# Start of the trunk kernel reworked: packed meta-token load, finer input loads, PE warm-up, and key/value preparation moved into the first query projection

A Trainium2 kernel in Tile, reviewed for correctness before it was run.

## The reference

~~~python
import jax
import jax.numpy as jnp
from jax import lax
import numpy as np
D_MODEL = 2048
BATCH = 1
SEQ = 256
DEPTH = 2
N_META = 16
EPS = 1e-6
NEG = -1e30
ATT_BLOCK = 128
SWA_HEADS = 16
SWA_KV_HEADS = 4
SWA_HEAD_DIM = 64
SWA_WINDOW = 128
MLA_HEADS = 16
MLA_Q_RANK = 512
MLA_KV_RANK = 256
MLA_NOPE_DIM = 64
MLA_ROPE_DIM = 32
MLA_V_DIM = 64
ROPE_THETA = 10000.0
REC_EXPAND = 128
REC_HEADS = D_MODEL // REC_EXPAND
REC_VDIM = D_MODEL // REC_HEADS
REC_CHUNK = 64
D_FF = 5632
CONV_WIDTH = 3
N_ATT_LAYERS = (DEPTH + 1) // 2
N_REC_LAYERS = DEPTH // 2
SWA_Q = SWA_HEADS * SWA_HEAD_DIM
SWA_KV = SWA_KV_HEADS * SWA_HEAD_DIM
ATT_IN = SWA_Q + 2 * SWA_KV + MLA_Q_RANK + MLA_KV_RANK + MLA_ROPE_DIM
ATT_OUT = SWA_Q + MLA_HEADS * MLA_V_DIM
REC_K = REC_HEADS * REC_EXPAND
REC_V = REC_HEADS * REC_VDIM
REC_IN = 2 * REC_K + 2 * REC_V
kernel_name = 'hybrid_swa_mla_hgrn2_convffn_meta'
def rms_norm(x, g):
    xf = x.astype(jnp.float32)
    y = xf * lax.rsqrt(jnp.mean(xf * xf, axis=-1, keepdims=True) + EPS)
    return (y * g.astype(jnp.float32)).astype(x.dtype)
def pad_front(a, block):
    pad = (-N_META) % block
    widths = [(0, 0), (pad, 0)] + [(0, 0)] * (a.ndim - 2)
    return jnp.pad(a, widths), pad
def apply_rope(x, cos, sin):
    x1, x2 = jnp.split(x.astype(jnp.float32), 2, axis=-1)
    shape = (cos.shape[0],) + (1,) * (x.ndim - 3) + (cos.shape[1],)
    c, s = cos.reshape(shape), sin.reshape(shape)
    return jnp.concatenate([x1 * c - x2 * s, x2 * c + x1 * s], axis=-1).astype(x.dtype)
def sliding_window_sink_attention(q, k, v, sinks):
    B = q.shape[0]
    G = SWA_HEADS // SWA_KV_HEADS
    blk = ATT_BLOCK
    qp, pad = pad_front(q, blk)
    kp, _ = pad_front(k, blk)
    vp, _ = pad_front(v, blk)
    T = qp.shape[1]
    NB = T // blk
    qb = qp.reshape(B, NB, blk, SWA_KV_HEADS, G, SWA_HEAD_DIM)
    def band(a):
        ab = a.reshape(B, NB, blk, SWA_KV_HEADS, SWA_HEAD_DIM)
        prev = jnp.concatenate([jnp.zeros_like(ab[:, :1]), ab[:, :-1]], axis=1)
        return jnp.concatenate([prev, ab], axis=2)
    kb, vb = band(kp), band(vp)
    s = jnp.einsum('bnqkgd,bnskd->bnkgqs', qb, kb, preferred_element_type=jnp.float32) * (SWA_HEAD_DIM ** -0.5)
    qi = jnp.arange(blk)[:, None]
    kj = jnp.arange(2 * blk)[None, :]
    rel = qi + blk - kj
    in_window = (rel >= 0) & (rel < SWA_WINDOW)
    key_pos = jnp.arange(NB)[:, None] * blk + jnp.arange(2 * blk)[None, :] - blk
    key_ok = key_pos >= pad
    mask = in_window[None] & key_ok[:, None, :]
    s = jnp.where(mask[None, :, None, None], s, NEG)
    sink = sinks.astype(jnp.float32).reshape(SWA_KV_HEADS, G)[None, None, :, :, None, None]
    m = jnp.maximum(jnp.max(s, axis=-1, keepdims=True), sink)
    p = jnp.exp(s - m)
    p = p / (jnp.sum(p, axis=-1, keepdims=True) + jnp.exp(sink - m))
    o = jnp.einsum('bnkgqs,bnskd->bnqkgd', p.astype(vb.dtype), vb)
    return o.reshape(B, T, SWA_Q)[:, pad:]
def latent_attention(c_q, c_kv, k_rope, q_norm, w_uq, kv_norm, w_ukv, cos, sin):
    B, L = c_q.shape[:2]
    blk = ATT_BLOCK
    q = (rms_norm(c_q, q_norm) @ w_uq).reshape(B, L, MLA_HEADS, MLA_NOPE_DIM + MLA_ROPE_DIM)
    q_nope = q[..., :MLA_NOPE_DIM]
    q_rope = apply_rope(q[..., MLA_NOPE_DIM:], cos, sin)
    kv = (rms_norm(c_kv, kv_norm) @ w_ukv).reshape(B, L, MLA_HEADS, MLA_NOPE_DIM + MLA_V_DIM)
    k_nope = kv[..., :MLA_NOPE_DIM]
    v = kv[..., MLA_NOPE_DIM:]
    k_rope = apply_rope(k_rope, cos, sin)
    q_nope, pad = pad_front(q_nope, blk)
    q_rope, _ = pad_front(q_rope, blk)
    k_nope, _ = pad_front(k_nope, blk)
    k_rope, _ = pad_front(k_rope, blk)
    v, _ = pad_front(v, blk)
    T = q_nope.shape[1]
    NB = T // blk
    scale = (MLA_NOPE_DIM + MLA_ROPE_DIM) ** -0.5
    key_pos = jnp.arange(T)
    def query_block(args):
        qn, qr, n = args
        s = (jnp.einsum('bqhd,bshd->bhqs', qn, k_nope, preferred_element_type=jnp.float32)
             + jnp.einsum('bqhd,bsd->bhqs', qr, k_rope, preferred_element_type=jnp.float32)) * scale
        q_pos = n * blk + jnp.arange(blk)
        mask = (key_pos[None, :] <= q_pos[:, None]) & (key_pos[None, :] >= pad)
        p = jax.nn.softmax(jnp.where(mask, s, NEG), axis=-1)
        return jnp.einsum('bhqs,bshd->bqhd', p.astype(v.dtype), v)
    qn_b = q_nope.reshape(B, NB, blk, MLA_HEADS, MLA_NOPE_DIM).transpose(1, 0, 2, 3, 4)
    qr_b = q_rope.reshape(B, NB, blk, MLA_HEADS, MLA_ROPE_DIM).transpose(1, 0, 2, 3, 4)
    o = lax.map(query_block, (qn_b, qr_b, jnp.arange(NB)))
    return o.transpose(1, 0, 2, 3, 4).reshape(B, T, MLA_HEADS * MLA_V_DIM)[:, pad:]
def attention_mixer(h, w_in, sinks, q_norm, w_uq, kv_norm, w_ukv, w_out, cos, sin):
    B, L, _ = h.shape
    z = h @ w_in
    cuts = [SWA_Q, SWA_Q + SWA_KV, SWA_Q + 2 * SWA_KV, SWA_Q + 2 * SWA_KV + MLA_Q_RANK,
            SWA_Q + 2 * SWA_KV + MLA_Q_RANK + MLA_KV_RANK]
    q_a, k_a, v_a, c_q, c_kv, k_r = jnp.split(z, cuts, axis=-1)
    o_a = sliding_window_sink_attention(
        q_a.reshape(B, L, SWA_HEADS, SWA_HEAD_DIM),
        k_a.reshape(B, L, SWA_KV_HEADS, SWA_HEAD_DIM),
        v_a.reshape(B, L, SWA_KV_HEADS, SWA_HEAD_DIM), sinks)
    o_b = latent_attention(c_q, c_kv, k_r, q_norm, w_uq, kv_norm, w_ukv, cos, sin)
    return jnp.concatenate([o_a, o_b], axis=-1) @ w_out
def hgrn2_mixer(h, w_in, lower_bound, out_norm, w_out):
    B, L, _ = h.shape
    z = h @ w_in
    q, f, i, g = jnp.split(z, [REC_K, 2 * REC_K, 2 * REC_K + REC_V], axis=-1)
    lb = lower_bound.astype(jnp.float32)
    log_f = jnp.logaddexp(jnp.log(lb), jnp.log1p(-lb) + jax.nn.log_sigmoid(f.astype(jnp.float32)))
    k = 1.0 - jnp.exp(log_f)
    q = jax.nn.silu(q.astype(jnp.float32))
    def heads(a, d):
        return a.reshape(B, L, REC_HEADS, d)
    qp, pad = pad_front(heads(q, REC_EXPAND), REC_CHUNK)
    kp, _ = pad_front(heads(k, REC_EXPAND), REC_CHUNK)
    gp, _ = pad_front(heads(log_f, REC_EXPAND), REC_CHUNK)
    vp, _ = pad_front(heads(i.astype(jnp.float32), REC_VDIM), REC_CHUNK)
    T = qp.shape[1]
    NC = T // REC_CHUNK
    def to_chunks(a):
        return a.reshape(B, NC, REC_CHUNK, REC_HEADS, a.shape[-1]).transpose(1, 0, 3, 2, 4)
    causal = jnp.tril(jnp.ones((REC_CHUNK, REC_CHUNK), dtype=bool))[:, :, None]
    def chunk_step(S, inp):
        qc, kc, vc, gc = inp
        b = jnp.cumsum(gc, axis=2)
        o_inter = jnp.einsum('bhtk,bhkv->bhtv', qc * jnp.exp(b), S)
        diff = b[:, :, :, None, :] - b[:, :, None, :, :]
        decay = jnp.exp(jnp.where(causal, diff, -jnp.inf))
        att = jnp.einsum('bhtk,bhtsk,bhsk->bhts', qc, decay, kc)
        o = o_inter + jnp.einsum('bhts,bhsv->bhtv', att, vc)
        b_last = b[:, :, -1:, :]
        S = (jnp.exp(b_last[:, :, 0, :])[..., None] * S
             + jnp.einsum('bhsk,bhsv->bhkv', kc * jnp.exp(b_last - b), vc))
        return S, o
    S0 = jnp.zeros((B, REC_HEADS, REC_EXPAND, REC_VDIM), jnp.float32)
    _, o = lax.scan(chunk_step, S0, (to_chunks(qp), to_chunks(kp), to_chunks(vp), to_chunks(gp)))
    o = o.transpose(1, 0, 3, 2, 4).reshape(B, T, REC_HEADS, REC_VDIM)[:, pad:]
    o = rms_norm(o, out_norm) * jax.nn.silu(heads(g.astype(jnp.float32), REC_VDIM))
    return o.reshape(B, L, REC_V).astype(h.dtype) @ w_out
def conv_ffn(h, w_up, w_gate, conv_w, conv_b, w_down):
    u = h @ w_up
    a = h @ w_gate
    a = lax.conv_general_dilated(
        a, conv_w[:, None, :], window_strides=(1,), padding=[(CONV_WIDTH - 1, 0)],
        dimension_numbers=('NWC', 'WIO', 'NWC'), feature_group_count=D_FF) + conv_b
    return (jax.nn.silu(a) * u) @ w_down
def setup_inputs(seed: int = 0) -> dict:
    key = jax.random.key(seed)
    ks = jax.random.split(key, 24)
    f32 = jnp.float32
    def w(k, shape, fan_in):
        return jax.random.normal(k, shape, f32) * (fan_in ** -0.5)
    def gain(k, shape):
        return 1.0 + 0.02 * jax.random.normal(k, shape, f32)
    NA, NR = N_ATT_LAYERS, N_REC_LAYERS
    return {
        'x': jax.random.normal(ks[0], (BATCH, SEQ, D_MODEL), f32),
        'meta_tokens': jax.random.normal(ks[1], (N_META, D_MODEL), f32),
        'mix_norm': gain(ks[2], (DEPTH, D_MODEL)),
        'ffn_norm': gain(ks[3], (DEPTH, D_MODEL)),
        'final_norm': gain(ks[4], (D_MODEL,)),
        'att_w_in': w(ks[5], (NA, D_MODEL, ATT_IN), D_MODEL),
        'att_sinks': 0.5 * jax.random.normal(ks[6], (NA, SWA_HEADS), f32),
        'mla_q_norm': gain(ks[7], (NA, MLA_Q_RANK)),
        'mla_w_uq': w(ks[8], (NA, MLA_Q_RANK, MLA_HEADS * (MLA_NOPE_DIM + MLA_ROPE_DIM)), MLA_Q_RANK),
        'mla_kv_norm': gain(ks[9], (NA, MLA_KV_RANK)),
        'mla_w_ukv': w(ks[10], (NA, MLA_KV_RANK, MLA_HEADS * (MLA_NOPE_DIM + MLA_V_DIM)), MLA_KV_RANK),
        'att_w_out': w(ks[11], (NA, ATT_OUT, D_MODEL), ATT_OUT),
        'rec_w_in': w(ks[12], (NR, D_MODEL, REC_IN), D_MODEL),
        'rec_lower_bounds': jax.random.normal(ks[13], (NR, REC_K), f32),
        'rec_out_norm': gain(ks[14], (NR, REC_VDIM)),
        'rec_w_out': w(ks[15], (NR, REC_V, D_MODEL), REC_V),
        'ffn_w_up': w(ks[16], (DEPTH, D_MODEL, D_FF), D_MODEL),
        'ffn_w_gate': w(ks[17], (DEPTH, D_MODEL, D_FF), D_MODEL),
        'ffn_conv_w': w(ks[18], (DEPTH, CONV_WIDTH, D_FF), CONV_WIDTH),
        'ffn_conv_b': 0.01 * jax.random.normal(ks[19], (DEPTH, D_FF), f32),
        'ffn_w_down': w(ks[20], (DEPTH, D_FF, D_MODEL), D_FF),
    }
def reference(x, meta_tokens, mix_norm, ffn_norm, final_norm, att_w_in, att_sinks, mla_q_norm,
              mla_w_uq, mla_kv_norm, mla_w_ukv, att_w_out, rec_w_in, rec_lower_bounds, rec_out_norm,
              rec_w_out, ffn_w_up, ffn_w_gate, ffn_conv_w, ffn_conv_b, ffn_w_down):
    B = x.shape[0]
    meta = jnp.broadcast_to(meta_tokens[None].astype(x.dtype), (B, N_META, D_MODEL))
    hs = jnp.concatenate([meta, x], axis=1)
    L = hs.shape[1]
    half = MLA_ROPE_DIM // 2
    inv_freq = ROPE_THETA ** (-2.0 * jnp.arange(half, dtype=jnp.float32) / MLA_ROPE_DIM)
    ang = jnp.arange(L).astype(jnp.float32)[:, None] * inv_freq[None, :]
    cos, sin = jnp.cos(ang), jnp.sin(ang)
    sm = jax.nn.softmax(rec_lower_bounds.astype(jnp.float32), axis=0)
    lower = jnp.cumsum(sm.at[0].set(0.0), axis=0)
    for layer in range(DEPTH):
        h = rms_norm(hs, mix_norm[layer])
        if layer % 2 == 0:
            a = layer // 2
            hs = hs + attention_mixer(h, att_w_in[a], att_sinks[a], mla_q_norm[a], mla_w_uq[a],
                                      mla_kv_norm[a], mla_w_ukv[a], att_w_out[a], cos, sin)
        else:
            r = layer // 2
            hs = hs + hgrn2_mixer(h, rec_w_in[r], lower[r], rec_out_norm[r], rec_w_out[r])
        h = rms_norm(hs, ffn_norm[layer])
        hs = hs + conv_ffn(h, ffn_w_up[layer], ffn_w_gate[layer], ffn_conv_w[layer],
                           ffn_conv_b[layer], ffn_w_down[layer])
    return rms_norm(hs, final_norm)[:, N_META:]
_drawn_inputs = setup_inputs
def setup_inputs(seed=0):
    import zlib
    import numpy as np
    out = dict(_drawn_inputs(seed))
    spreads = {}
    factors = {'mix_norm': 3.524,
     'final_norm': 8.204,
     'att_sinks': 64.0,
     'mla_q_norm': 8.0,
     'mla_kv_norm': 8.0,
     'rec_out_norm': 18.172,
     'ffn_conv_b': 39.971,
     'ffn_norm': 8.0}
    for name, (base, spread) in spreads.items():
        noise = np.random.default_rng([zlib.crc32(name.encode()), seed]).standard_normal(out[name].shape)
        drawn = base * np.exp(spread * noise) if base else spread * noise
        out[name] = jnp.asarray(drawn.astype(out[name].dtype))
    for name, factor in factors.items():
        out[name] = (out[name] * factor).astype(out[name].dtype)
    return out
~~~

## The kernel before

This version passed the check below.

Parts that the change does not touch are left out, as marked.

~~~python
from contextlib import ExitStack
from itertools import chain
import concourse.bass as bass
import concourse.tile as tile
from concourse import mybir
from concourse._compat import with_exitstack
F = mybir.dt.float32
R = mybir.dt.float32r
U8 = mybir.dt.uint8
AF = mybir.ActivationFunctionType
OP = mybir.AluOpType
PSUM = bass.MemoryType.PSUM
P = 128
D = 2048
NK = D // P
NM = 16
T = 272
FF = 5632
EPS = 1e-6
NEG = -1e30
KP = 4
CW = 256
@with_exitstack
def trunk_kernel(ctx, tc, x, meta_tokens, mix_norm, ffn_norm, final_norm, att_w_in, att_sinks,
# ... lines 25 to 27 left out
    V, S, G, PE = nc.vector, nc.scalar, nc.gpsimd, nc.tensor
    const = ctx.enter_context(tc.tile_pool(name="const", bufs=1))
    raws = ctx.enter_context(tc.tile_pool(name="raws", bufs=3))
    his = ctx.enter_context(tc.tile_pool(name="his", bufs=4))
    los = ctx.enter_context(tc.tile_pool(name="los", bufs=4))
    nrm = ctx.enter_context(tc.tile_pool(name="nrm", bufs=1))
    psm = ctx.enter_context(tc.tile_pool(name="psm", bufs=4, space=PSUM))
    psa = ctx.enter_context(tc.tile_pool(name="psa", bufs=1, space=PSUM))
    def exp_ln_tables(after=None):
        if after is None:
            return S.preload_act_table_set("natural_log_exp_and_others")
# ... lines 39 to 42 left out
    ident = const.tile([P, P], F, name="ident")
# ... lines 44 to 46 left out
    ones = const.tile([P, P], F, name="ones")
    G.memset(ones, 1.0)
    epsc = const.tile([P, 1], F, name="epsc")
    G.memset(epsc, EPS)
    hs = const.tile([P, NK, T], F, name="hs")
    xs = const.tile([P, NK, 2, T], R, name="xs")
    xh, xl = xs[:, :, 0, :], xs[:, :, 1, :]
    gains = const.tile([P, 71], F, name="gains")
    MIX, QN, KVN, RON, FFN = 0, 32, 36, 38, 39
    convs = const.tile([P, 2, 4, 44], F, name="convs")
    later = []
    def load_vectors(pool, rows, n, at_once=False):
        base = rows[0][1]
        g_n = pool.tile([n, P], F, name=f"g_n{base}")
# ... lines 61 to 64 left out
        def turn():
            pg = psm.tile([P, n], F, name="mm")
# ... lines 67 to 69 left out
    def load_convs(pool):
        c_n = pool.tile([88, 2, 2, P], F, name="c_n")
# ... lines 72 to 75 left out
        def turn():
            pc = psm.tile([P, 4, 88], F, name="mm")
# ... lines 78 to 80 left out
        return turn
    def spread(steps):
        for _ in steps:
            if later:
                later.pop(0)()
            yield
    turns_of = [0, 0]
    def fetch(w, k0, nk, c0, ncols=CW):
        raw = raws.tile([P, nk, ncols], F, name="raw")
        nc.sync.dma_start(raw, w[k0 * P:(k0 + nk) * P, c0:c0 + ncols].rearrange("(k p) c -> p k c", p=P))
        return raw
    def split(raw):
        hi = his.tile(list(raw.shape), R, name="hi")
        lo = los.tile(list(raw.shape), R, name="lo")
        S.copy(hi, raw)
        V.tensor_sub(lo, raw, hi.bitcast(F))
        return hi, lo
    def piece(w, k0, nk, c0, ncols=CW):
        return split(fetch(w, k0, nk, c0, ncols))
    def mm3(ps, wh, wl, mh, ml, start, stop):
        PE.matmul(ps, wh, mh, start=start, stop=False)
        PE.matmul(ps, wh, ml, start=False, stop=False)
        PE.matmul(ps, wl, mh, start=False, stop=stop)
    def stream(ps, w, c0, k0, nk, mov, n):
        per = CW // P
        for a in range(0, nk, KP):
            b = min(KP, nk - a)
            ws = [piece(w, k0 + a, b, c0 + c * CW) for c in range(len(ps) // per)]
            for k in range(b):
                mh, ml = mov(a + k)
                for o, p in enumerate(ps):
                    hi, lo = ws[o // per]
                    cs = slice((o % per) * P, (o % per + 1) * P)
                    mm3(p[:, :n], hi[:, k, cs], lo[:, k, cs], mh, ml, a + k == 0, a + k == nk - 1)
                yield
    def banks(n=2):
        return [psm.tile([P, T], F, name="mm") for _ in range(n)]
    def project(w, c0, k0, nk, mov, n):
        ps = banks()
        for _ in stream(ps, w, c0, k0, nk, mov, n):
            pass
        return ps
    def weave(main, filler):
        for n in main:
            for _ in range(n):
                next(filler, None)
    def drain(gen):
        for _ in gen:
            pass
    def movx(t0):
        return lambda k: (xh[:, k, t0:T], xl[:, k, t0:T])
    acc = nrm.tile([P, T], F, name="acc")
    def prep_hi(i, gcol, t0=0):
        S.activation(xh[:, i, t0:], hs[:, i, t0:], AF.Copy, scale=gains[:, gcol + i:gcol + i + 1])
    def prep_lo(i, gcol, t0=0):
        g = gains[:, gcol + i:gcol + i + 1]
        V.scalar_tensor_tensor(xl[:, i, t0:], hs[:, i, t0:], g, xh[:, i, t0:].bitcast(F), op0=OP.mult,
                               op1=OP.subtract)
    def prep(i, gcol, t0=0, adder=V):
        prep_hi(i, gcol, t0)
        prep_lo(i, gcol, t0)
        squares(hs[:, i, t0:], i == 0, t0, None, adder)
    def squares(src, first, t0=0, a=None, adder=V):
        a = acc if a is None else a
        n = src.shape[-1]
        if first:
            S.activation(a[:, t0:t0 + n], src, AF.Square)
            return
        sq = nrm.tile([P, T], F, name="sq", bufs=2)
        S.activation(sq[:, :n], src, AF.Square)
        adder.tensor_add(a[:, t0:t0 + n], a[:, t0:t0 + n], sq[:, :n])
    def rstd_of(dim, t0=0, a=None, name="rstd"):
        a = acc if a is None else a
        n = T - t0
        ps = psa.tile([P, T], F, name="s", bufs=2)
        PE.matmul(ps[:, :n], ones, a[:, t0:], start=True, stop=True)
        v = nrm.tile([P, T], F, name="nv")
        V.tensor_scalar(v[:, :n], ps[:, :n], 1.0 / dim, EPS, op0=OP.mult, op1=OP.add)
        y = nrm.tile([P, T], F, name=name)
        S.activation(y[:, t0:], v[:, :n], AF.Ln)
        S.activation(y[:, t0:], y[:, t0:], AF.Exp, scale=-0.5)
        w = nrm.tile([P, T], F, name="nw")
# ... lines 163 to 165 left out
        V.tensor_mul(y[:, t0:], y[:, t0:], w[:, :n])
        return y
    with tc.tile_pool(name="start", bufs=1) as st:
        m_n = st.tile([NM, D], F, name="m_n")
        x_n = st.tile([P, 2, D], F, name="x_n")
        def load(c):
            cs = slice(c * 512, (c + 1) * 512)
            for b in range(2):
                nc.sync.dma_start(x_n[:, b, cs], x[0, b * P:(b + 1) * P, cs])
        turn_mix = load_vectors(st, [(mix_norm.rearrange("l (k p) -> (l k) p", p=P), MIX, 32)], 32, True)
        nc.scalar.dma_start(m_n, meta_tokens)
        ps_kv = banks(4)
        cuts = [0, 1, 2, *range(4, NK, 2)]
        parts = {}
        def fetch_kv(k):
            n = min([c for c in cuts if c > k] + [NK]) - k
            parts[k] = fetch(att_w_in[0], k, n, 1024, 512)
        halves = {}
        def highs(k):
            halves[k] = his.tile(list(parts[k].shape), R, name="hi")
            S.copy(halves[k], parts[k])
        def lows(k):
            lo = los.tile(list(parts[k].shape), R, name="lo")
            V.tensor_sub(lo, parts[k], halves[k].bitcast(F))
            parts[k] = halves[k], lo
        def multiply(k):
            k0 = max(c for c in cuts if c <= k)
            hi, lo = parts[k0]
            for o, p in enumerate(ps_kv):
                cs = slice(o * P, (o + 1) * P)
                mm3(p, hi[:, k - k0, cs], lo[:, k - k0, cs], xh[:, k, :], xl[:, k, :], k == 0, k == NK - 1)
        load(0)
        for k in cuts[:3]:
            fetch_kv(k)
        load(1)
        E = mybir.EngineType
        with tc.manual_schedule(engines={E.PE, E.DVE, E.Activation}):
            turn_mix()
            for i in range(NK + 3):
                if i < NK:
                    cs = slice(i * P, (i + 1) * P)
                    ps = psa.tile([P, T], F, name="t", bufs=2)
                    PE.transpose(ps[:, 0:NM], m_n[:, cs], ident[:NM, :NM])
                    PE.transpose(ps[:, NM:NM + P], x_n[:, 0, cs], ident)
                    PE.transpose(ps[:, NM + P:], x_n[:, 1, cs], ident)
                    V.tensor_copy(hs[:, i, :], ps)
                    prep_hi(i, MIX)
                if 0 < i <= NK:
                    prep_lo(i - 1, MIX)
                    squares(hs[:, i - 1, :], i == 1, 0, None, G)
                if i - 1 in halves:
                    lows(i - 1)
                if i in parts:
                    highs(i)
                    more = [c for c in cuts if c not in parts]
                    if more:
                        fetch_kv(more[0])
                if i in (3, 7):
                    load(i // 4 + 2)
                if i >= 3:
                    multiply(i - 3)
    def attention():
        rs = rstd_of(D)
        w_in, w_uq, w_ukv, w_out = att_w_in[0], mla_w_uq[0], mla_w_ukv[0], att_w_out[0]
        with tc.tile_pool(name="att", bufs=1, reuse_waits="tile") as at:
            m_swa = at.tile([P, 3, P], F, name="m_swa")
# ... lines 232 to 237 left out
            m_q2 = at.tile([P, 2, P], F, name="m_q2")
# ... lines 239 to 241 left out
            m_m3 = at.tile([P, T], F, name="m_m3")
            m_s3 = at.tile([P, 144], F, name="m_s3")
            def last_masks():
                keys, rel, tok = [at.tile([P, 384], F, name="sc", bufs=3) for _ in range(3)]
                G.iota(tok[:, :P].rearrange("p (a b) -> p a b", b=32), pattern=[[0, 4], [1, 32]], base=240,
                       channel_multiplier=0, allow_small_or_imprecise_dtypes=True)
                tokc = at.tile([P, 2], F, name="mx", bufs=4)[:, 0:1]
                V.scalar_tensor_tensor(tok[:, P:2 * P], ident, 1.0, tok[:, :P], op0=OP.mult, op1=OP.mult,
                                       accum_out=tokc)
                G.iota(keys[:, :T], pattern=[[1, T]], base=0, channel_multiplier=0,
                       allow_small_or_imprecise_dtypes=True)
                V.tensor_scalar(rel[:, :T], keys[:, :T], tokc, None, op0=OP.subtract)
                V.tensor_scalar(m_m3, rel[:, :T], 0.0, NEG, op0=OP.is_gt, op1=OP.mult)
                V.tensor_scalar(m_s3, rel[:, P:T], -127.0, NEG, op0=OP.is_lt, op1=OP.mult)
                V.tensor_add(m_s3, m_s3, m_m3[:, P:])
            sink = at.tile([P, 16], F, name="sink")
            nsink = at.tile([P, 16], F, name="nsink")
            sink3 = at.tile([P, 4], F, name="sink3")
            nsink3 = at.tile([P, 4], F, name="nsink3")
            oh = at.tile([P, 8, T], R, name="oh")
            ol = at.tile([P, 8, T], R, name="ol")
            qh = at.tile([P, 4, T], R, name="qh")
            ql = at.tile([P, 4, T], R, name="ql")
            ckv = at.tile([P, 2, T], F, name="ckv")
            kvh = at.tile([P, 2, 384], R, name="kvh")
            kvl = at.tile([P, 2, 384], R, name="kvl")
            cs = at.tile([P, 2, T], F, name="cs")
            swap = [(i + 16) % 32 for i in range(32)]
            kr = at.tile([P, 2, T], F, name="kr")
            qacc = at.tile([P, T], F, name="qacc")
            kvacc = at.tile([P, T], F, name="kvacc")
            G.memset(kvh[:, :, T:].bitcast(F), 0.0)
            G.memset(kvl[:, :, T:].bitcast(F), 0.0)
            def softmax(ps, n1, n2, mask, scale, snk, nsnk, sc=None):
                n = n1 + n2
                if sc is None:
                    sc = at.tile([P, 384], F, name="sc", bufs=3)
                mx = at.tile([P, 2], F, name="mx", bufs=4)
                parts = [(0, n1), (n1, n)] if n2 else [(0, n1)]
                c = len(parts)
                for q, (a, b) in enumerate(parts):
                    m = mask[q] if isinstance(mask, tuple) else mask[:, a:b]
                    V.tensor_tensor_reduce(sc[:, a:b], ps[:, a:b], m, scale=1.0, scalar=-3e38,
                                           op0=OP.add, op1=OP.max, accum_out=mx[:, q:q + 1])
                nm = at.tile([P, 2], F, name="nm", bufs=4)
                if nsnk is not None:
                    V.tensor_scalar(nm[:, :c], mx[:, :c], -scale, nsnk, op0=OP.mult, op1=OP.min)
                else:
                    V.tensor_scalar(nm[:, :c], mx[:, :c], -scale, None, op0=OP.mult)
                sm = at.tile([P, 2], F, name="sm", bufs=4)
                for q, (a, b) in enumerate(parts):
                    S.activation(sc[:, a:b], sc[:, a:b], AF.Exp, scale=scale, bias=nm[:, q:q + 1],
                                 accum_out=sm[:, q:q + 1])
                if snk is not None:
                    es = at.tile([P, 2], F, name="es", bufs=4)
                    S.activation(es[:, :c], nm[:, :c], AF.Exp, bias=snk)
                    V.tensor_add(sm[:, :c], sm[:, :c], es[:, :c])
                ri = at.tile([P, 2], F, name="ri", bufs=4)
                V.reciprocal(ri[:, :c], sm[:, :c])
                for q, (a, b) in enumerate(parts):
                    V.tensor_scalar(sc[:, a:b], sc[:, a:b], ri[:, q:q + 1], None, op0=OP.mult)
                return sc
            def out_split(ps, h_ap, l_ap):
                S.copy(h_ap, ps)
                V.tensor_sub(l_ap, ps, h_ap.bitcast(F))
            def out_part(k0, nk, xs, g):
                ps = banks()
                yield from stream(ps, w_out, g * CW, k0, nk, xs, T)
                for o in range(2):
                    V.tensor_add(hs[:, 2 * g + o, :], hs[:, 2 * g + o, :], ps[o])
            halves = [out_part(0, 8, lambda k: (oh[:, k, :], ol[:, k, :]), g) for g in range(8)]
            quarters = [out_part(8, 4, lambda k: (xh[:, 8 + k, :], xl[:, 8 + k, :]), g) for g in range(8)]
            with tc.tile_pool(name="swa", bufs=1, reuse_waits="tile") as sw:
                ks = sw.tile([P, 2, 4, T], R, name="ks")
                vz = sw.tile([P, 3, 4, 2, P], F, name="vz")
                G.memset(vz, 0.0)
                p3 = [sw.tile([P, 256], F, name=f"p3_{i}") for i in range(2)]
                for i in range(2):
                    G.memset(p3[i], 0.0)
                vt = [at.tile([P, 384], F, name="sc", bufs=3) for _ in range(2)]
                for o in range(2):
                    G.memset(vt[o][:, T:], 0.0)
                    V.tensor_mul(vt[o][:, :T], ps_kv[2 + o], rs)
                for o in range(2):
                    kf = at.tile([P, T], F, name="cq", bufs=2)
                    V.tensor_mul(kf, ps_kv[o], rs)
                    for jh in range(2):
                        a = slice(jh * 64, jh * 64 + 64)
                        j = 2 * o + jh
                        S.copy(ks[a, 0, j, :], kf[a])
                        G.tensor_sub(ks[a, 1, j, :], kf[a], ks[a, 0, j, :].bitcast(F))
                for p in range(2):
                    a, b = slice(p * 64, p * 64 + 64), slice(64 - p * 64, 128 - p * 64)
                    nc.gpsimd.dma_start(ks[b, :, p::2, :], ks[a, :, p::2, :])
                def values():
                    for o in range(2):
                        pt = psa.tile([P, 3, P], F, name="t", bufs=2)
                        for k in range(3):
                            PE.transpose(pt[:, k, :], vt[o][:, k * P:(k + 1) * P], ident)
                        for p in range(2):
                            S.copy(vz[:, :, 2 * o:2 * o + 2, p, p * 64:p * 64 + 64],
                                   pt.rearrange("q k (j d) -> q k j d", d=64))
                scale = 64.0 ** -0.5
                qas = {}
                cqs = []
                lasts = {}
                def queries(j, ps=None):
                    ps = ps or banks()
                    yield from stream(ps, w_in, j * CW, 0, NK, movx(0), T)
                    qas[j] = qa = sw.tile([P, 4, T], R, name="qa", bufs=2)
                    for o in range(2):
                        qf = at.tile([P, T], F, name="cq", bufs=2)
                        V.tensor_mul(qf, ps[o], rs)
                        for p in range(2):
                            a, b = slice(p * 64, p * 64 + 64), slice(64 - p * 64, 128 - p * 64)
                            S.copy(qa[a, 2 * o + p, :], qf[a])
                            V.tensor_sub(qa[b, 2 * o + p, :], qf[a], qa[a, 2 * o + p, :].bitcast(F))
                    lasts[j] = sw.tile([P, 4, 32], R, name="qlast", bufs=2)
                    S.copy(lasts[j], qa[:, :, 240:].bitcast(F))
                turn_norms = load_vectors(sw, [(mla_q_norm.rearrange("l (k p) -> (l k) p", p=P), QN, 4),
                                               (mla_kv_norm.rearrange("l (k p) -> (l k) p", p=P), KVN, 2),
                                               (rec_out_norm, RON, 1)], 7)
                later.extend([
                    lambda: nc.sync.dma_start(sink, bass.AP(tensor=att_sinks.tensor, offset=att_sinks.offset,
                                                            ap=[[0, P], [1, 16]])),
                    *[lambda r=r: nc.sync.dma_start(sink3[32 * r:32 * (r + 1), :],
                                                    bass.AP(tensor=att_sinks.tensor, offset=att_sinks.offset + r,
                                                            ap=[[0, 32], [4, 4]])) for r in range(4)],
                    lambda: nc.sync.dma_start(cs, rope.rearrange("i p t -> p i t"))])
                turns = [load_vectors(sw, [(ffn_norm.rearrange("l (k p) -> (l k) p", p=P), FFN, 32)], 32),
                         load_convs(sw)]
                def turned():
                    for t in turns:
                        t()
                        yield
                def swa(j):
                    qa = qas[j]
                    pt_s = at.tile([P, 4, 416], F, name="pt_s", bufs=2)
                    p3t = sw.tile([P, 4, 16], F, name="p3t", bufs=2)
                    es = {}
                    def product(ps, q, j, a, b):
                        PE.matmul(ps, q, ks[:, 0, j, a:b], start=True, stop=False)
                        PE.matmul(ps, q, ks[:, 1, j, a:b], start=False, stop=True)
                    def scores(i):
                        h = 4 * j + i
                        ss = psa.tile([P, 384], F, name="s", bufs=2)
                        product(ss[:, :P], qa[:, i, :P], j, 0, P)
                        product(ss[:, P:], qa[:, i, P:256], j, 0, 256)
                        es[i] = softmax(ss, P, 256, m_swa.rearrange("p a b -> p (a b)"), scale,
                                        sink[:, h:h + 1], nsink[:, h:h + 1])
                    yield 3 if j else 6
                    s3 = psa.tile([P, 144], F, name="s", bufs=2)
                    product(s3, lasts[j].rearrange("p h t -> p (h t)"), j, P, T)
                    e3 = softmax(s3, 144, 0, m_s3, scale, sink3[:, j:j + 1], nsink3[:, j:j + 1], p3[j % 2])
                    scores(0)
                    yield 4
                    for i in range(4):
                        if i < 3:
                            scores(i + 1)
                            yield 2
                        if i == 0:
                            t3 = psa.tile([P, 2, P], F, name="t", bufs=2)
                            for k in range(2):
                                PE.transpose(t3[:, k, :], e3[:, k * P:(k + 1) * P], ident)
                            t3v = t3.rearrange("q k (h t) -> q k h t", t=32)[:, :, :, 16:]
                            S.copy(pt_s[:, :, 400:], t3v[:, 0])
                            S.copy(p3t, t3v[:, 1])
                        tt = psa.tile([P, 384], F, name="t", bufs=2)
                        for k in range(3):
                            PE.transpose(tt[:, k * P:(k + 1) * P], es[i][:, k * P:(k + 1) * P], ident)
                        S.copy(pt_s[:, i, 0:256], tt[:, 0:256])
                        V.tensor_copy(pt_s[:, i, 272:400], tt[:, 256:384])
                        yield 3
                        it, p = i // 2, i % 2
                        if p == 1:
                            po = psm.tile([P, T], F, name="mm")
                            for pp in range(2):
                                hh = 2 * it + pp
                                PE.matmul(po[:, 0:256], vz[:, 0, j, pp, :], pt_s[:, hh, 0:256],
                                          start=(pp == 0), stop=False, skip_group_check=True)
                                PE.matmul(po[:, P:T], vz[:, 1, j, pp, :], pt_s[:, hh, 272:416],
                                          start=False, stop=False, skip_group_check=True)
                                PE.matmul(po[:, 256:T], vz[:, 2, j, pp, :], p3t[:, hh, :],
                                          start=False, stop=(pp == 1), skip_group_check=True)
                            out_split(po, oh[:, 2 * j + it, :], ol[:, 2 * j + it, :])
                def latent_q(g):
                    ps = banks()
                    yield from stream(ps, w_in, 1536 + g * CW, 0, NK, movx(0), T)
                    for o in range(2):
                        cq = at.tile([P, T], F, name="cq", bufs=2) if g else ckv[:, o, :]
                        cqs.append(cq)
                        V.tensor_mul(cq, ps[o], rs)
                        squares(cq, g + o == 0, 0, qacc)
                def latent_q_norm():
                    rq = rstd_of(512, 0, qacc, "rq")
                    for c, cq in enumerate(cqs):
                        V.scalar_tensor_tensor(cq, cq, gains[:, QN + c:QN + c + 1], rq, op0=OP.mult, op1=OP.mult)
                        S.copy(qh[:, c, :], cq)
                        V.tensor_sub(ql[:, c, :], cq, qh[:, c, :].bitcast(F))
                def latent_kv():
                    ps = banks()
                    for n, _ in enumerate(stream(ps, w_in, 2048, 0, NK, movx(0), T)):
                        if n == 3:
                            latent_q_norm()
                        yield
                    for o in range(2):
                        V.tensor_mul(ckv[:, o, :], ps[o], rs)
                        squares(ckv[:, o, :], o == 0, 0, kvacc)
                def latent_kv_norm():
                    rkv = rstd_of(256, 0, kvacc, "rkv")
                    for o in range(2):
                        V.scalar_tensor_tensor(ckv[:, o, :], ckv[:, o, :], gains[:, KVN + o:KVN + o + 1],
# ... lines 454 to 456 left out
                def rotary():
                    pr = psm.tile([P, T], F, name="mm")
                    for a in range(0, NK, 8):
                        raw = raws.tile([P, 8, 32], F, name="raw")
                        nc.sync.dma_start(raw, w_in[a * P:(a + 8) * P, 2304:2336].rearrange("(k p) c -> p k c", p=P))
                        wr = his.tile([P, 8, P], R, name="hi")
# ... lines 463 to 465 left out
                        for k in range(8):
                            for n, m in enumerate((xh, xl)):
                                PE.matmul(pr, wr[:, k, :], m[:, a + k, :], start=(a + k + n == 0),
                                          stop=(a + k == NK - 1 and n == 1))
                            if k % 2:
                                yield
                        if a == 0:
                            latent_kv_norm()
                    S.copy(kr[0:32, 0, :], pr[32:64])
                    V.tensor_add(kr[0:32, 0, :], kr[0:32, 0, :], pr[0:32])
                    V.tensor_mul(kr[0:32, 0, :], kr[0:32, 0, :], rs[0:32])
                    V.stream_shuffle(kr[0:32, 1, :], kr[0:32, 0, :], swap)
                    for i in range(2):
                        V.tensor_mul(kr[0:32, i, :], kr[0:32, i, :], cs[0:32, i, :])
                    V.tensor_add(kr[0:32, 0, :], kr[0:32, 0, :], kr[0:32, 1, :])
                drain(spread(queries(0, [psa.tile([P, T], F, name="t", bufs=2) for _ in range(2)])))
                for a, b in ((sink, nsink), (sink3, nsink3)):
                    V.tensor_scalar(b, a, -1.0, None, op0=OP.mult)
                values()
                turn_norms()
                last_masks()
                turns_of[:] = [0, 2]
                filler = chain(queries(1), latent_q(0), queries(2), turned(), queries(3), latent_q(1), latent_kv(),
                               rotary())
                for j in range(4):
                    while j not in qas:
                        next(filler)
                    weave(swa(j), filler)
                for _ in filler:
                    next(halves[0], None)
            with tc.tile_pool(name="mla", bufs=1, reuse_waits="tile") as ml:
                q3 = [ml.tile([P, 4, P], F, name="mq3")] * 2
                p3 = [ml.tile([P, 384], F, name="mp3")] * 2
                km = [ml.tile([P, 4, T], F, name=f"km{i}") for i in range(2)]
                vz = [ml.tile([P, 3, 4, P], F, name=f"mvz_{i}") for i in range(2)]
# ... lines 501 to 507 left out
                def heads(g):
                    b = g % 2
                    qms[g] = qm = ml.tile([P, 4, T], F, name="qm", bufs=2)
                    ps = banks(3 if g else 2)
                    if not g:
                        ps.append(psa.tile([P, T], F, name="t", bufs=2))
                    for a in range(0, 4, 2):
                        raw = raws.tile([P, 2, 384], F, name="raw")
                        nc.sync.dma_start(raw, w_uq[a * P:(a + 2) * P, 384 * g:384 * (g + 1)]
                                          .rearrange("(k p) c -> p k c", p=P))
                        hi = his.tile([P, 2, 384], R, name="hi")
                        lo = los.tile([P, 2, 384], R, name="lo")
                        rv = raw.rearrange("p k (h c) -> p k h c", c=96)
                        for d0, n in ((0, 64), (64, 32)):
                            d = slice(4 * d0, 4 * (d0 + n))
                            hv = hi[:, :, d].rearrange("p k (h c) -> p k h c", c=n)
                            S.copy(hv, rv[:, :, :, d0:d0 + n])
                            V.tensor_sub(lo[:, :, d].rearrange("p k (h c) -> p k h c", c=n), rv[:, :, :, d0:d0 + n],
                                         hv.bitcast(F))
                        for k in range(2):
                            for o in range(3):
                                d = slice(o * P, (o + 1) * P)
                                mm3(ps[o], hi[:, k, d], lo[:, k, d], qh[:, a + k, :], ql[:, a + k, :],
                                    a + k == 0, a + k == 3)
                            yield
                    for i in range(4):
                        a = slice(64 * (i % 2), 64 * (i % 2) + 64)
                        S.copy(qm[0:64, i, :], ps[i // 2][a])
                    t1 = ml.tile([P, T], F, name="t1")
                    t2 = ml.tile([P, T], F, name="t2")
                    V.stream_shuffle(t2, ps[2], swap)
                    V.tensor_mul(t1, ps[2], cs[:, 0, :])
                    V.tensor_mul(t2, t2, cs[:, 1, :])
                    V.tensor_add(t1, t1, t2)
                    for i in range(4):
                        S.copy(qm[64:96, i, :], t1[32 * i:32 * i + 32])
                    raw = raws.tile([P, 2, 512], F, name="raw")
                    nc.sync.dma_start(raw, w_ukv[:, 512 * g:512 * (g + 1)].rearrange("(k p) c -> p k c", p=P))
                    hi = his.tile([P, 2, 2, 256], R, name="hi")
                    lo = los.tile([P, 2, 2, 256], R, name="lo")
# ... lines 548 to 553 left out
                    for o in range(2):
                        for k in range(2):
                            mm3(ps[o], hi[:, k, 0, o * P:(o + 1) * P], lo[:, k, 0, o * P:(o + 1) * P],
                                kvh[:, k, :T], kvl[:, k, :T], k == 0, k == 1)
                        yield
                    for o in range(2):
                        S.copy(km[b][0:64, 2 * o, :], ps[o][0:64])
                        S.copy(km[b][0:64, 2 * o + 1, :], ps[o][64:])
                    for t in range(3):
                        ps = psm.tile([P, CW], F, name="mm")
                        ts_ = slice(t * P, (t + 1) * P)
                        for k in range(2):
                            PE.matmul(ps, kvh[:, k, ts_], hi[:, k, 1, :], start=(k == 0), stop=False)
                            PE.matmul(ps, kvh[:, k, ts_], lo[:, k, 1, :], start=False, stop=False)
                            PE.matmul(ps, kvl[:, k, ts_], hi[:, k, 1, :], start=False, stop=(k == 1))
                        for p in range(2):
                            S.copy(vz[b][:, t, p::2, p * 64:p * 64 + 64],
                                   ps.rearrange("q (i p d) -> q i p d", p=2, d=64)[:, :, p, :])
                        yield
                def mla(g):
                    b = g % 2
                    qm = qms[g]
                    pt_s = at.tile([P, 4, 416], F, name="pt_s", bufs=2)
                    p3t = ml.tile([P, 4, 16], F, name="mp3t", bufs=2)
                    es = {}
                    def scores(i):
                        ss = psa.tile([P, 384], F, name="s", bufs=2)
# ... lines 581 to 587 left out
                    s3 = psa.tile([P, T], F, name="s", bufs=2)
# ... lines 589 to 593 left out
                    for i in range(4):
# ... lines 595 to 597 left out
                        if i == 0:
                            t3 = psa.tile([P, 3, P], F, name="t", bufs=2)
# ... lines 600 to 604 left out
                        tt = psa.tile([P, 384], F, name="t", bufs=2)
# ... lines 606 to 610 left out
                        if i % 2:
                            po = psm.tile([P, T], F, name="mm")
# ... lines 613 to 639 left out
    def ffn(l, t_a, t_u, t_x):
# ... lines 641 to 643 left out
        with tc.tile_pool(name=f"ffn{l}", bufs=2) as fp:
            for f0, nf in ((0, 12), (12, 12), (24, 12), (36, 8)):
                hh = fp.tile([P, 12, T], R, name="hh", bufs=1)
                hl = fp.tile([P, 12, T], R, name="hl", bufs=1)
                for f in range(0, nf, 2):
# ... lines 649 to 653 left out
                    for o in range(2):
                        ft = f0 + f + o
                        cw = [convs[:, l, w, ft:ft + 1] for w in range(4)]
                        a = fp.tile([P, T + 2], F, name="a")
# ... lines 658 to 660 left out
                        y = fp.tile([P, T], F, name="y")
# ... lines 662 to 666 left out
                        s = fp.tile([P, T], F, name="s", bufs=4)
# ... lines 668 to 673 left out
                    for o in range(2):
                        s = ss[o]
                        if l:
                            u = fp.tile([P, T], F, name="u")
# ... lines 678 to 697 left out
    def recurrence():
# ... lines 699 to 707 left out
        with tc.tile_pool(name="rec", bufs=1) as rp:
            lm = rp.tile([P, 7, 2, P], U8, name="lm")
            lmf = rp.tile([P, P], F, name="lmf")
# ... lines 711 to 719 left out
            mA = rp.tile([64, 258], F, name="mA")
# ... lines 721 to 727 left out
            oh = rp.tile([P, NK, 258], R, name="roh")
            ol = rp.tile([P, NK, 258], R, name="rol")
            xA = rp.tile([P, 2, P], F, name="xA")
            atA = rp.tile([P, 2, 258], F, name="atA")
            G.memset(xA, 0.0)
            G.memset(atA, 0.0)
            ones_r = rp.tile([P, P], R, name="ones_r")
# ... lines 735 to 742 left out
            def log_sigmoid(z, n):
                e = rp.tile([P, 544], F, name="e")[:, :n]
# ... lines 745 to 754 left out
            def heads(pr):
                c0 = pr * CW
                Pt = rp.tile([P, U], F, name="Pt", bufs=2)
                St = rp.tile([P, U], F, name="St", bufs=2)
                Kt = rp.tile([P, U], F, name="Kt", bufs=2)
                Qt = rp.tile([P, 516], F, name="Qt", bufs=2)
                vn = rp.tile([P, 5, P], F, name="vn", bufs=2)
                gt = rp.tile([P, 2, 258], F, name="gt", bufs=2)
                zi = rp.tile([P, U], F, name="zi")
# ... lines 764 to 767 left out
                z = rp.tile([P, 544], F, name="z", bufs=2)
# ... lines 769 to 784 left out
                zq = rp.tile([P, 544], F, name="z", bufs=2)[:, :516]
# ... lines 786 to 795 left out
                for n, _ in enumerate(stream(ps, w_in, 6144 + c0, 0, NK, movx(t_o), no)):
                    if n == 11:
                        for k0, k1 in ((0, 3), (3, 5)):
                            pt = psa.tile([P, 3, P], F, name="t", bufs=2)
# ... lines 800 to 804 left out
                zg = rp.tile([P, 544], F, name="z", bufs=2)[:, :516]
# ... lines 806 to 812 left out
            def mix(pr):
                Pt, St, Kt, Qt, vn, gt = made.pop(pr)
                at_ = rp.tile([P, 3, 2, P], F, name="at_")
                pd = psa.tile([P, 2, 2, P], F, name="s", bufs=2)
# ... lines 817 to 823 left out
                for i in range(8):
                    m = 1 << i
                    xk = rp.tile([P, 2 * P], F, name="xk", bufs=2)
                    xq = rp.tile([P, 2 * P], F, name="xq", bufs=2)
# ... lines 828 to 861 left out
                    pl = psa.tile([P, 2 * P], F, name="s", bufs=2)
# ... lines 863 to 874 left out
                xa = rp.tile([P, 2, 258], F, name="xa")
# ... lines 876 to 881 left out
                for h in range(2):
                    pA = psa.tile([P, 258], F, name="s", bufs=2)
# ... lines 884 to 888 left out
                for h in range(2):
                    po = psa.tile([P, 258], F, name="t", bufs=2)
# ... lines 891 to 898 left out
                o2 = rp.tile([P, 2, 258], F, name="o2")
                o2r = rp.tile([P, 2, 2, 258], R, name="o2r")
# ... lines 901 to 905 left out
                for h in range(2):
                    pn = psa.tile([P, 258], F, name="s", bufs=2)
# ... lines 908 to 934 left out
    def turn_some():
        for c in unturned[:2]:
            pt = psa.tile([P, 2, P], F, name="t", bufs=2)
# ... lines 938 to 941 left out
    def up_both(c0):
        ps = [psm.tile([P, 512], F, name="mm") for _ in range(2)]
# ... lines 944 to 953 left out
    def down_rows(g, f0, nf, hh, hl):
        on, gain = rows["on"], rows["gain"]
        cs = slice(512 * g, 512 * (g + 1))
        ps = [psm.tile([P, 512], F, name="mm") for _ in range(2)]
# ... lines 958 to 968 left out
        for b in range(2):
# ... lines 970 to 975 left out
            if final:
                sq = rows["pool"].tile([P, 512], F, name="sqr", bufs=2)
# ... lines 978 to 982 left out
    def last_norm(b):
        on, gain = rows["on"], rows["gain"]
        v, r, w = [rows["pool"].tile([P, 1], F, name=n, bufs=2) for n in ("lv", "lr", "lw")]
# ... lines 986 to 1006 left out
    fin = ctx.enter_context(tc.tile_pool(name="fin", bufs=1))
    on = fin.tile([P, 2, D], F, name="on")
    gain = fin.tile([P, D], F, name="gain")
    ssq = [fin.tile([P, 4], F, name=f"ssq{b}") for b in range(2)]
# ... lines 1011 to 1014 left out
_INS = ['x', 'meta_tokens', 'mix_norm', 'ffn_norm', 'final_norm', 'att_w_in', 'att_sinks', 'mla_q_norm',
        'mla_w_uq', 'mla_kv_norm', 'mla_w_ukv', 'att_w_out', 'rec_w_in', 'rec_out_norm', 'rec_w_out',
        'ffn_w_up', 'ffn_w_gate', 'ffn_conv_w', 'ffn_conv_b', 'ffn_w_down']
def _rope():
# ... lines 1019 to 1023 left out
    return np.stack([np.tile(c, (8, 1)), np.tile(np.concatenate([-s, s], axis=0), (4, 1))]).astype(np.float32)
def kernel(**inputs):
# ... lines 1026 to 1030 left out
    for name in _INS:
        a = np.ascontiguousarray(inputs[name])
        arrays[f"in_{name}_dram"] = a
        args.append(nc.dram_tensor(f"in_{name}_dram", a.shape, mybir.dt.from_np(a.dtype), kind="ExternalInput").ap())
    a = _rope()
    arrays["rope_dram"] = a
    args.append(nc.dram_tensor("rope_dram", a.shape, F, kind="ExternalInput").ap())
    args.append(nc.dram_tensor("out_0_dram", (1, 256, D), F, kind="ExternalOutput").ap())
# ... lines 1039 to 1043 left out
~~~

## The change

The change shortens the start of the kernel. Meta tokens are loaded in sixteen small blocks that fill all 128 partitions, so two full transposes replace sixteen narrow ones. The first input columns arrive in smaller transfers, a few unused matmuls keep the tensor engine active, and the K/V product trails the transposes by two trips instead of three. The first norm and the key, value and norm-gain work move inside the query projections, so the tensor engine does not wait for them.

~~~diff
--- before.py
+++ after.py
@@ -165,16 +165,21 @@
         V.tensor_scalar(w[:, :n], w[:, :n], -0.5, 1.5, op0=OP.mult, op1=OP.add)
         V.tensor_mul(y[:, t0:], y[:, t0:], w[:, :n])
         return y
     with tc.tile_pool(name="start", bufs=1) as st:
-        m_n = st.tile([NM, D], F, name="m_n")
+        m_n = st.tile([P, 2, P], F, name="m_n")
         x_n = st.tile([P, 2, D], F, name="x_n")
-        def load(c):
-            cs = slice(c * 512, (c + 1) * 512)
+        def load(c0, n):
+            cs = slice(c0, c0 + n)
             for b in range(2):
                 nc.sync.dma_start(x_n[:, b, cs], x[0, b * P:(b + 1) * P, cs])
+        def idle():
+            ps = psa.tile([P, P], F, name="s", bufs=2)
+            PE.matmul(ps, ones, ones, start=True, stop=True)
         turn_mix = load_vectors(st, [(mix_norm.rearrange("l (k p) -> (l k) p", p=P), MIX, 32)], 32, True)
-        nc.scalar.dma_start(m_n, meta_tokens)
+        for j in range(2):
+            for k in range(8):
+                (nc.scalar if k % 2 else nc.gpsimd).dma_start(m_n[k * NM:(k + 1) * NM, j, :], meta_tokens[:, (8 * j + k) * P:(8 * j + k + 1) * P])
         ps_kv = banks(4)
         cuts = [0, 1, 2, *range(4, NK, 2)]
         parts = {}
         def fetch_kv(k):
@@ -193,24 +198,34 @@
             hi, lo = parts[k0]
             for o, p in enumerate(ps_kv):
                 cs = slice(o * P, (o + 1) * P)
                 mm3(p, hi[:, k - k0, cs], lo[:, k - k0, cs], xh[:, k, :], xl[:, k, :], k == 0, k == NK - 1)
-        load(0)
-        for k in cuts[:3]:
-            fetch_kv(k)
-        load(1)
+        load(0, 256)
+        fetch_kv(0)
+        load(256, 256)
+        fetch_kv(1)
+        fetch_kv(2)
+        load(512, 512)
         E = mybir.EngineType
         with tc.manual_schedule(engines={E.PE, E.DVE, E.Activation}):
+            for _ in range(4):
+                idle()
             turn_mix()
-            for i in range(NK + 3):
+            for j in range(2):
+                ps = psa.tile([P, 8, NM], F, name="t", bufs=2)
+                PE.transpose(ps.rearrange("p k t -> p (k t)"), m_n[:, j, :], ident)
+                V.tensor_copy(hs[:, 8 * j:8 * j + 8, 0:NM], ps)
+            for i in range(NK + 2):
                 if i < NK:
                     cs = slice(i * P, (i + 1) * P)
-                    ps = psa.tile([P, T], F, name="t", bufs=2)
-                    PE.transpose(ps[:, 0:NM], m_n[:, cs], ident[:NM, :NM])
-                    PE.transpose(ps[:, NM:NM + P], x_n[:, 0, cs], ident)
-                    PE.transpose(ps[:, NM + P:], x_n[:, 1, cs], ident)
-                    V.tensor_copy(hs[:, i, :], ps)
+                    ps = psa.tile([P, 2, P], F, name="t", bufs=2)
+                    for b in range(2):
+                        PE.transpose(ps[:, b, :], x_n[:, b, cs], ident)
+                    V.tensor_copy(hs[:, i, NM:], ps.rearrange("p b t -> p (b t)"))
                     prep_hi(i, MIX)
+                    if i < 2:
+                        idle()
+                        idle()
                 if 0 < i <= NK:
                     prep_lo(i - 1, MIX)
                     squares(hs[:, i - 1, :], i == 1, 0, None, G)
                 if i - 1 in halves:
@@ -220,13 +235,13 @@
                     more = [c for c in cuts if c not in parts]
                     if more:
                         fetch_kv(more[0])
                 if i in (3, 7):
-                    load(i // 4 + 2)
-                if i >= 3:
-                    multiply(i - 3)
+                    load(i // 4 * 512 + 512, 512)
+                if i >= 2:
+                    multiply(i - 2)
     def attention():
-        rs = rstd_of(D)
+        rs = None
         w_in, w_uq, w_ukv, w_out = att_w_in[0], mla_w_uq[0], mla_w_ukv[0], att_w_out[0]
         with tc.tile_pool(name="att", bufs=1, reuse_waits="tile") as at:
             m_swa = at.tile([P, 3, P], F, name="m_swa")
             G.memset(m_swa, 0.0)
@@ -320,23 +335,27 @@
                     G.memset(p3[i], 0.0)
                 vt = [at.tile([P, 384], F, name="sc", bufs=3) for _ in range(2)]
                 for o in range(2):
                     G.memset(vt[o][:, T:], 0.0)
-                    V.tensor_mul(vt[o][:, :T], ps_kv[2 + o], rs)
-                for o in range(2):
-                    kf = at.tile([P, T], F, name="cq", bufs=2)
-                    V.tensor_mul(kf, ps_kv[o], rs)
-                    for jh in range(2):
-                        a = slice(jh * 64, jh * 64 + 64)
-                        j = 2 * o + jh
-                        S.copy(ks[a, 0, j, :], kf[a])
-                        G.tensor_sub(ks[a, 1, j, :], kf[a], ks[a, 0, j, :].bitcast(F))
-                for p in range(2):
-                    a, b = slice(p * 64, p * 64 + 64), slice(64 - p * 64, 128 - p * 64)
-                    nc.gpsimd.dma_start(ks[b, :, p::2, :], ks[a, :, p::2, :])
+                def keys():
+                    nonlocal rs
+                    rs = rstd_of(D)
+                    for o in range(2):
+                        V.tensor_mul(vt[o][:, :T], ps_kv[2 + o], rs)
+                    for o in range(2):
+                        kf = at.tile([P, T], F, name="cq", bufs=2)
+                        V.tensor_mul(kf, ps_kv[o], rs)
+                        for jh in range(2):
+                            a = slice(jh * 64, jh * 64 + 64)
+                            j = 2 * o + jh
+                            S.copy(ks[a, 0, j, :], kf[a])
+                            G.tensor_sub(ks[a, 1, j, :], kf[a], ks[a, 0, j, :].bitcast(F))
+                    for p in range(2):
+                        a, b = slice(p * 64, p * 64 + 64), slice(64 - p * 64, 128 - p * 64)
+                        nc.gpsimd.dma_start(ks[b, :, p::2, :], ks[a, :, p::2, :])
                 def values():
                     for o in range(2):
-                        pt = psa.tile([P, 3, P], F, name="t", bufs=2)
+                        pt = psa.tile([P, 3, P], F, name="s", bufs=2)
                         for k in range(3):
                             PE.transpose(pt[:, k, :], vt[o][:, k * P:(k + 1) * P], ident)
                         for p in range(2):
                             S.copy(vz[:, :, 2 * o:2 * o + 2, p, p * 64:p * 64 + 64],
@@ -477,16 +496,19 @@
                     V.stream_shuffle(kr[0:32, 1, :], kr[0:32, 0, :], swap)
                     for i in range(2):
                         V.tensor_mul(kr[0:32, i, :], kr[0:32, i, :], cs[0:32, i, :])
                     V.tensor_add(kr[0:32, 0, :], kr[0:32, 0, :], kr[0:32, 1, :])
-                drain(spread(queries(0, [psa.tile([P, T], F, name="t", bufs=2) for _ in range(2)])))
+                def at_steps(steps, calls):
+                    for n, _ in enumerate(steps):
+                        if n in calls:
+                            calls[n]()
+                        yield
+                drain(at_steps(spread(queries(0, [psa.tile([P, T], F, name="t", bufs=2) for _ in range(2)])), {4: keys}))
                 for a, b in ((sink, nsink), (sink3, nsink3)):
                     V.tensor_scalar(b, a, -1.0, None, op0=OP.mult)
-                values()
-                turn_norms()
                 last_masks()
                 turns_of[:] = [0, 2]
-                filler = chain(queries(1), latent_q(0), queries(2), turned(), queries(3), latent_q(1), latent_kv(),
+                filler = chain(at_steps(queries(1), {1: values, 7: turn_norms}), latent_q(0), queries(2), turned(), queries(3), latent_q(1), latent_kv(),
                                rotary())
                 for j in range(4):
                     while j not in qas:
                         next(filler)
~~~

## The check

The check is the build for the chip, then a run in the instruction-level simulator with its race detector on. The run must end, and the outputs must be finite and agree with the reference within bounds. The ways it can end:

A. it passes
B. a data race: two accesses to the same memory (SBUF, PSUM or DRAM) that nothing orders, a PSUM bank conflict among them
C. a semaphore race: a wait that different increments can meet, or an increment or clear that is not ordered with a wait and can change what the wait sees
D. deadlock or hang: instructions wait on each other for ever, whether the build finds the cycle, the simulator stops, or the run times out
E. NaN or inf turns up in an output or on the way
F. wrong values: finite, but they differ from the reference by more than the check allows
G. a read of memory that was never written or still holds another tile's data, or an access out of bounds
H. the build refuses the kernel: no space, an operand or instruction that the hardware rules do not allow, or a check of the builder such as low-precision accumulation
I. the chip stops the program with an error

## The review, before the run

**Input loads into `x_n` (least trust).** `x_n` is `[P, 2, D]` with D = 2048. Trip `i` transposes columns `i*128:(i+1)*128` of both halves, so all 2048 columns are read.
- The writers before the loop are `load(0, 256)`, `load(256, 256)` and `load(512, 512)`, which cover columns 0..1023.
- The loop has `if i in (3, 7): load(i // 4 * 512 + 512, 512)`.
- At i=3 this is 0*512+512 = 512, so columns 512..1023 are loaded a second time.
- At i=7 it is 1*512+512 = 1024, so columns 1024..1535 are loaded.
- No call covers 1536..2047. The old `load(i // 4 + 2)` gave blocks 2 and 3, columns 1024 and 1536. The new offset is short by 512.

Trips 12 to 15 therefore run `PE.transpose(ps[:, b, :], x_n[:, b, cs], ident)` on bytes that no instruction wrote. `start` is a fresh pool opened above the live pools, so the bytes hold the simulator's NaN fill. Nothing makes those transposes wait, because there is no writer. What they read feeds `hs[:, i, NM:]`, and through it `xh`, `xl`, `acc` and `ps_kv` and everything later. Finite wrong values are therefore unlikely.

**Repeated load at i=3.** It writes the same values, and the readers of those columns (i=4..7) follow both writes in the code. Tile orders the writes. This is wasteful but safe.

**Meta tokens.** `m_n[16k+t, j, c]` holds `meta[t, (8j+k)*128+c]`. The transpose puts it at `ps[c, k, t]`, and the copy goes to `hs[:, 8j+k, t]`. Indices and shapes agree, and all sixteen blocks are loaded.

**`idle()`.** It reads `ones`, which GPSIMD memsets earlier, and writes an "s" tile that nobody reads. Its release depends only on the matmul. There are eight calls over two slots, all on PE, so no cycle forms.

**PSUM.** Four "mm", two "s" and two "t" slots fill the eight banks that the Trainium skill's "PSUM — Partial Sum Buffer" page gives. `queries(0)` holds both "t" slots, while `keys()` at step 4 needs one "s" slot and frees the four `ps_kv` banks. `values()` was moved to "s" and its `[P, 3, P]` tile is 1536 bytes, within a bank.

**Shorter lag.** `multiply(i - 2)` needs `prep_lo(k)` and `lows(k)`, both issued at trip k+1. It runs at k+2, and the range NK+2 reaches k=15. `his` has four slots: the write for cut 6 comes at i=6, and cut 0's last use is `multiply(0)` at i=2.

**`rs`.** It is None until `keys()` assigns it through `nonlocal`. `queries(0)` uses it only after its 16 steps, so it is set by then.

**"sc" slots.** `last_masks()` now precedes `values()`. The two `vt` tiles hold two of three slots, so `tok` takes the third, `keys` can follow it there, and `rel` must wait for `vt`. The transposes of `vt` depend on `keys()`, `ident` and an "s" slot, and not on the masks. They can be scheduled ahead of the waiting write of `rel`, so this is tight but not a cycle.

**`turn_norms`.** It runs at step 7 of `queries(1)`, well before `latent_q_norm` reads the gains. Banks are free then: two are held by `queries(1)` and two are spare. Some of its body is not shown.

The build may therefore well succeed, and the run stops at the unwritten quarter of `x_n`. The main doubt is whether that is reported as an unwritten read or as a NaN.

A 2%, B 1%, C 1%, D 3%, E 34%, F 2%, G 55%, H 2%, I 0%.

Forecast: G

## The result

The version produced NaN or inf.

~~~text
NonfiniteError: t_425 has 32768 nan elements, 100%
~~~

## The repair

A later version passed the same check. Against the failing version:

~~~diff
--- before.py
+++ after.py
@@ -230,19 +230,19 @@
                     squares(hs[:, i - 1, :], i == 1, 0, None, G)
                 if i - 1 in halves:
                     lows(i - 1)
                 if i in parts:
                     highs(i)
                     more = [c for c in cuts if c not in parts]
                     if more:
                         fetch_kv(more[0])
                 if i in (3, 7):
-                    load(i // 4 * 512 + 512, 512)
+                    load((i // 4 + 2) * 512, 512)
                 if i >= 2:
                     multiply(i - 2)
     def attention():
         rs = None
         w_in, w_uq, w_ukv, w_out = att_w_in[0], mla_w_uq[0], mla_w_ukv[0], att_w_out[0]
         with tc.tile_pool(name="att", bufs=1, reuse_waits="tile") as at:
             m_swa = at.tile([P, 3, P], F, name="m_swa")
             G.memset(m_swa, 0.0)
             for c in (0, 2):
~~~

## Why

**The fault.** The tile `x_n = st.tile([P, 2, D], F, name="x_n")` has D = 2048 columns per half. The change altered `load` from a block index, `cs = slice(c * 512, (c + 1) * 512)`, to a start column and a length, `cs = slice(c0, c0 + n)`. The calls inside the loop were converted with the wrong base.

The old call was `load(i // 4 + 2)`, so trips 3 and 7 loaded blocks 2 and 3, which start at columns 1024 and 1536. The new call is `load(i // 4 * 512 + 512, 512)`. It adds 512 where two blocks, 1024, were needed. The coverage in the failing version is:

- before the loop: `load(0, 256)`, `load(256, 256)` and `load(512, 512)` write columns 0..1023;
- trip 3: 0 * 512 + 512 = 512, so columns 512..1023 are written a second time;
- trip 7: 1 * 512 + 512 = 1024, so columns 1024..1535 are written;
- columns 1536..2047 are written by nothing, in either half.

**How the message comes about.** Trip `i` reads columns `i * P` to `(i + 1) * P` of both halves through `PE.transpose(ps[:, b, :], x_n[:, b, cs], ident)`. Trips 0 to 11 read loaded data. Trip 12 is the first to read from column 1536. No instruction writes those bytes, so the read has no writer to wait for, and the simulator's fill for unwritten memory is NaN.

Both halves are missing, so all 128 × 2 × 128 = 32768 elements of the `[P, 2, P]` tile become NaN. That is the count in `t_425 has 32768 nan elements, 100%`. A missing half would have left part of the tile finite.

**The repair.** It has one line, `load((i // 4 + 2) * 512, 512)`. Trip 3 now loads columns 1024..1535 and trip 7 loads 1536..2047, so the five calls cover 0..2047 exactly once. It also removes the repeated load of 512..1023, which wrote the same values and is not what the message reports.

This cures the fault, because the missing data is now loaded before trips 12 to 15 read it. Nothing is zeroed or masked to quiet the check.

The rest of the change stands unaltered in the later version that passed. That covers the packed meta-token loads, `idle()`, the shorter lag in `multiply(i - 2)`, `keys()` inside the first query projection, and the moved `values` and `turn_norms`. None of them caused this failure.

**Not settled.** The log does not say which instruction touched `t_425` when the error was raised. The transposed tile `ps`, made with `name="t"`, fits in name, in size and in being wholly NaN. The 256-column slice `hs[:, i, NM:]` that is copied from it has the same number of elements, but its tile is named `hs`. Both lead back to the same unwritten columns.

## On a chip

Yes, it would do harm: columns 1536..2047 of every token from `x` would be whatever those SBUF bytes held before, while the meta tokens, which come from `m_n`, would be right. The wrong values would pass into `hs` and on to the output, and no line in the code as printed would stop the run. This rests on the code; what the bytes would hold on a chip is not shown.

## The review in hindsight

The review found the cause exactly. It evaluated `load(i // 4 * 512 + 512, 512)` at i = 3 and i = 7, listed the columns written, and set that against the 2048 columns read. "No call covers 1536..2047" is the step that decided it.

It then chose another letter, G at 55% against E at 34%. The wrong step is the greater weight on an unwritten read than on a NaN, a choice that the review named as its main doubt. G assumes that the read itself is refused. The review had already written that the bytes "hold the simulator's NaN fill" and that nothing makes the transposes wait. A read that is filled with NaN and allowed to run yields NaN, and the printed error shows that this happened here. It also judged that the bytes were fresh and did not belong to an earlier tile, and the NaN agrees with that.

Its clearances of the shorter lag, the `rs` assignment, the "sc" slots and the PSUM banks agree with the later version, which passed with all of them unchanged.

## What to carry to other kernels

When a helper's argument changes from a block index to a start column, recompute every call with numbers, including those inside loops, and check that the union of the ranges written covers the range read. A range written twice in such a list hints that another range is missing; here 512..1023 came twice and 1536..2047 never. Here an operand that no instruction wrote ended the run with a NaN error, and the element count in the message can be matched against tile shapes to help find the place.
